# A change to a kernel

A Trainium2 kernel in raw Bass for eight cores. Each change is traced through the code before it is run; then its result is given, and at the end why.

## The reference

~~~python
import math
import jax, jax.numpy as jnp
from jax import lax
import numpy as np
D_MODEL = 2048
BATCH = 8
SEQ = 2048
DEPTH = 1
CHUNK = 64
N_META = 16
E_CONV = D_MODEL // 2
E_SSM = D_MODEL // 2
CONV_WIDTH = 31
SSM_GROUP = 16
SSM_STATE = 64
N_SSM_GROUPS = E_SSM // SSM_GROUP
NORM_EPS = 1e-6
LN_EPS = 1e-5
DT_MIN = 1e-3
DT_MAX = 1e-1
IN_SPLITS = (E_CONV, E_CONV, E_CONV, E_SSM, E_SSM, D_MODEL, D_MODEL)
IN_WIDTH = sum(IN_SPLITS)
kernel_name = "gated_conformer_s5_hybrid_block"
def _rmsnorm(x, gain):
    x32 = x.astype(jnp.float32)
    y = x32 * lax.rsqrt(jnp.mean(x32 * x32, axis=-1, keepdims=True) + NORM_EPS)
    return (y * gain.astype(jnp.float32)).astype(x.dtype)
def _layernorm(x, gain, bias):
    x32 = x.astype(jnp.float32)
    mu = jnp.mean(x32, axis=-1, keepdims=True)
    var = jnp.mean(jnp.square(x32 - mu), axis=-1, keepdims=True)
    y = (x32 - mu) * lax.rsqrt(var + LN_EPS)
    return (y * gain.astype(jnp.float32) + bias.astype(jnp.float32)).astype(x.dtype)
def _split_columns(p):
    idx = np.cumsum(IN_SPLITS)[:-1].tolist()
    return jnp.split(p, idx, axis=-1)
def _conformer_conv(v, g, z, dw_w, dw_b, ln_g, ln_b):
    a = v * jax.nn.sigmoid(g)
    a = lax.conv_general_dilated(
        a, dw_w.astype(a.dtype), window_strides=(1,),
        padding=[(CONV_WIDTH - 1, 0)],
        dimension_numbers=("NWC", "WIO", "NWC"),
        feature_group_count=E_CONV) + dw_b
    a = _layernorm(a, ln_g, ln_b)
    a = jax.nn.silu(a)
    return a * jax.nn.silu(z)
def _s5_scan(u, lam_re, lam_im, log_step, b_re, b_im, c_re, c_im, d_skip):
    bsz, L, _ = u.shape
    u32 = u.astype(jnp.float32).reshape(bsz, L, N_SSM_GROUPS, SSM_GROUP)
    lam = lax.complex(jnp.minimum(lam_re.astype(jnp.float32), -1e-4),
                      lam_im.astype(jnp.float32))
    step = jnp.exp(log_step.astype(jnp.float32))[:, None]
    lam_bar = jnp.exp(lam * step)
    b_mat = lax.complex(b_re.astype(jnp.float32), b_im.astype(jnp.float32))
    b_bar = ((lam_bar - 1.0) / lam)[..., None] * b_mat
    bu = jnp.einsum("gph,blgh->blgp", b_bar, u32.astype(jnp.complex64))
    a = jnp.broadcast_to(lam_bar, bu.shape)
    def combine(left, right):
        a_l, b_l = left
        a_r, b_r = right
        return a_r * a_l, a_r * b_l + b_r
    _, states = lax.associative_scan(combine, (a, bu), axis=1)
    c_mat = lax.complex(c_re.astype(jnp.float32), c_im.astype(jnp.float32))
    y = jnp.real(jnp.einsum("ghp,blgp->blgh", c_mat, states))
    y = y + d_skip.astype(jnp.float32).reshape(N_SSM_GROUPS, SSM_GROUP) * u32
    return y.reshape(bsz, L, E_SSM).astype(u.dtype)
def setup_inputs(seed: int = 0) -> dict:
    key = jax.random.key(seed)
    ks = jax.random.split(key, 24)
    f32 = jnp.float32
    nrm = lambda k, shape, scale: jax.random.normal(k, shape, f32) * scale
    n_idx = jnp.arange(SSM_STATE, dtype=f32)
    lam_re = -0.5 + 0.01 * jax.random.normal(ks[10], (N_SSM_GROUPS, SSM_STATE), f32)
    lam_im = math.pi * n_idx[None, :] + 0.01 * jax.random.normal(ks[11], (N_SSM_GROUPS, SSM_STATE), f32)
    log_step = jax.random.uniform(ks[12], (N_SSM_GROUPS,), f32,
                                  math.log(DT_MIN), math.log(DT_MAX))
    return {
        "x": nrm(ks[0], (BATCH, SEQ, D_MODEL), 1.0),
        "meta": nrm(ks[1], (N_META, D_MODEL), 1.0),
        "norm_g": 1.0 + nrm(ks[2], (D_MODEL,), 0.01),
        "w_in": nrm(ks[3], (D_MODEL, IN_WIDTH), D_MODEL ** -0.5),
        "b_gate": nrm(ks[4], (2 * D_MODEL,), 0.01),
        "dw_w": nrm(ks[5], (CONV_WIDTH, 1, E_CONV), CONV_WIDTH ** -0.5),
        "dw_b": nrm(ks[6], (E_CONV,), 0.01),
        "ln_g": 1.0 + nrm(ks[7], (E_CONV,), 0.01),
        "ln_b": nrm(ks[8], (E_CONV,), 0.01),
        "w_conv": nrm(ks[9], (E_CONV, D_MODEL), E_CONV ** -0.5),
        "lam_re": lam_re,
        "lam_im": lam_im,
        "log_step": log_step,
        "b_re": nrm(ks[13], (N_SSM_GROUPS, SSM_STATE, SSM_GROUP), (2 * SSM_GROUP) ** -0.5),
        "b_im": nrm(ks[14], (N_SSM_GROUPS, SSM_STATE, SSM_GROUP), (2 * SSM_GROUP) ** -0.5),
        "c_re": nrm(ks[15], (N_SSM_GROUPS, SSM_GROUP, SSM_STATE), (2 * SSM_STATE) ** -0.5),
        "c_im": nrm(ks[16], (N_SSM_GROUPS, SSM_GROUP, SSM_STATE), (2 * SSM_STATE) ** -0.5),
        "d_skip": nrm(ks[17], (E_SSM,), 1.0),
        "w_glu": nrm(ks[18], (E_SSM, E_SSM), E_SSM ** -0.5),
        "b_glu": nrm(ks[19], (E_SSM,), 0.01),
        "w_ssm": nrm(ks[20], (E_SSM, D_MODEL), E_SSM ** -0.5),
        "w_out": nrm(ks[21], (D_MODEL, D_MODEL), D_MODEL ** -0.5),
        "final_g": 1.0 + nrm(ks[22], (D_MODEL,), 0.01),
    }
def reference(x, meta, norm_g, w_in, b_gate, dw_w, dw_b, ln_g, ln_b, w_conv,
              lam_re, lam_im, log_step, b_re, b_im, c_re, c_im, d_skip,
              w_glu, b_glu, w_ssm, w_out, final_g):
    bsz = x.shape[0]
    h = jnp.concatenate(
        [jnp.broadcast_to(meta[None].astype(x.dtype), (bsz, N_META, D_MODEL)), x], axis=1)
    for _ in range(DEPTH):
        xn = _rmsnorm(h, norm_g)
        proj = jnp.einsum("bld,de->ble", xn, w_in)
        v_c, g_c, z_c, u_s, z_s, gl_c, gl_s = _split_columns(proj)
        y_c = _conformer_conv(v_c, g_c, z_c, dw_w, dw_b, ln_g, ln_b)
        y_s = _s5_scan(u_s, lam_re, lam_im, log_step, b_re, b_im, c_re, c_im, d_skip)
        y_s = jax.nn.gelu(y_s)
        y_s = y_s * jax.nn.sigmoid(jnp.einsum("ble,ef->blf", y_s, w_glu) + b_glu)
        y_s = y_s * jax.nn.silu(z_s)
        gate_c = jax.nn.sigmoid(gl_c + b_gate[:D_MODEL])
        gate_s = jax.nn.sigmoid(gl_s + b_gate[D_MODEL:])
        merged = (gate_c * jnp.einsum("ble,ed->bld", y_c, w_conv)
                  + gate_s * jnp.einsum("ble,ed->bld", y_s, w_ssm))
        h = h + jnp.einsum("bld,de->ble", merged, w_out)
    out = _rmsnorm(h, final_g)
    return out[:, N_META:, :]
~~~

## The kernel

This version passes the check below. Parts that the changes do not touch are left out, as marked.

~~~python
import heapq
import math
from contextlib import ExitStack
import numpy as np
import concourse.bass as bass
import concourse.mybir as mybir
from concourse.bass_utils import run_bass_kernel_spmd
F32 = mybir.dt.float32
BF16 = mybir.dt.bfloat16
AF = mybir.ActivationFunctionType
ALU = mybir.AluOpType
D = 2048
SEQ = 2048
NM = 16
L = SEQ + NM
# ... lines 16 to 21 left out
NORM_EPS = 1e-6
# ... lines 23 to 35 left out
class Buf:
    __slots__ = ("ivs", "ov", "lw", "rd", "psum", "before")
    registry = {}
    def __init__(self, *ivs, psum=False):
        self.ivs, self.psum, self.lw, self.rd, self.before = ivs, psum, [], [], None
        self.ov = [self]
        seen = {id(self)}
        for (r, lo, hi) in ivs:
            lst = Buf.registry.setdefault(r, [])
            for (l2, h2, o) in lst:
                if l2 < hi and lo < h2 and id(o) not in seen:
                    seen.add(id(o))
                    self.ov.append(o)
                    o.ov.append(self)
            lst.append((lo, hi, self))
# ... lines 51 to 53 left out
class Sched:
# ... lines 55 to 57 left out
        self.src = {}
        self.order = {e: [] for e in self.ENG}
    def op(self, eng, fns, dur, reads=(), writes=(), prio=50, dsrc=None, nbytes=0, margin=0.0, after=(),
           tab=None, parts=()):
        o = Op()
        o.eng, o.dur, o.prio, o.dsrc, o.nbytes, o.margin = eng, dur, prio, dsrc, nbytes, margin
        o.fns = fns if isinstance(fns, list) else [fns]
        o.seq, o.tab = len(self.ops), tab
        deps = {}
        for b in reads:
            for v in b.ov:
                for p in v.lw:
                    deps[p.seq] = p
                if v.psum:
                    for p in v.rd:
                        if p.eng != eng:
                            deps[p.seq] = p
        for b in writes:
            for v in b.ov:
                for p in v.lw:
                    deps[p.seq] = p
                for p in v.rd:
                    deps[p.seq] = p
        for b in parts:
            if b.before is None or b.rd:
                b.before = {p.seq: p for v in b.ov for p in v.lw + v.rd}
                b.lw, b.rd = [], []
            else:
                for v in b.ov:
                    if v is not b:
                        b.before.update((p.seq, p) for p in v.lw + v.rd)
            deps.update(b.before)
        for p in after:
            deps[p.seq] = p
        for b in reads:
            b.rd.append(o)
        for b in writes:
            b.lw, b.rd, b.before = [o], [], None
        for b in parts:
            b.lw.append(o)
        o.deps = [p for p in deps.values() if p is not o]
        self.ops.append(o)
        return o
# ... lines 101 to 254 left out
    def resolve(self, sems):
        self.esrc = {e: Src(sems(e)) for e in self.ENG if e != "sp"}
# ... lines 257 to 259 left out
        for _, o in self.log:
# ... lines 261 to 276 left out
            for s, (v, p) in sorted(need.items(), key=lambda kv: -kv[1][1].seq):
                if kn.get(s, 0) >= v:
                    continue
                waits.append((s.sem, v))
# ... lines 281 to 297 left out
            self.prog[e].append((waits, o, sig))
    def emit(self, name, eng):
        for waits, o, sig in self.prog[name]:
            for sem, v in waits:
                eng.wait_ge(sem, v)
# ... lines 303 to 307 left out
def build():
    nc = bass.Bass("TRN2", target_bir_lowering=False)
    Buf.registry = {}
    S = Sched()
# ... lines 312 to 315 left out
    final_g = din("final_g", [D])
# ... lines 317 to 322 left out
    w_out = din("w_out", [2, 128, 16384])
# ... lines 324 to 333 left out
    m_scr = scratch("m_scr", [16, 128, 1024])
    es = ExitStack()
    with es:
        def sb(name, cols, dt):
            return es.enter_context(nc.sbuf_tensor(name, [128, cols], dt))
        XM = sb("XM", 16 * L, BF16)
        CY = sb("CY", 32768, BF16)
        WS = sb("WS", 16384, BF16)
        ST = sb("ST", 22320, BF16)
# ... lines 343 to 346 left out
        ps2 = [es.enter_context(nc.psum_tensor(f"ps{i}", [128, 1024], F32)) for i in range(4)]
        ps = [ps2[j // 2][:, (j % 2) * 512:(j % 2 + 1) * 512] for j in range(8)]
        psB = [Buf(psum=True) for _ in range(8)]
        def sems(name):
            return es.enter_context(nc.semaphore("s_" + name))
        def view(region, lo, nbytes, dt=BF16):
            ap = REG[region][:, lo // 2:(lo + nbytes) // 2] if region != "SM" else REG[region][:, lo // 4:(lo + nbytes) // 4]
            if region != "SM" and dt is F32:
                ap = ap.bitcast(F32)
            return ap
        def tile(region, lo, nbytes, dt=BF16):
            return view(region, lo, nbytes, dt), Buf((region, lo, lo + nbytes))
        def act(out_, in_, func, bias=0.0, scale=1.0, accum=None, n=512, reads=(), writes=(), **kw):
            kw["tab"] = {AF.Sqrt: "sqrt", AF.Exp: "exp", AF.Ln: "exp", AF.Sin: "silu", AF.Tanh: "silu", AF.Silu: "silu",
                         AF.Sigmoid: "sigmoid", AF.Gelu_apprx_tanh: "gelu"}.get(func)
            if accum is None:
                f = lambda e: e.activation(out=out_, in_=in_, func=func, bias=bias, scale=scale)
            else:
                f = lambda e: e.activation(out=out_, in_=in_, func=func, bias=bias, scale=scale, accum_out=accum)
            return S.op("act", f, 0.22 + n / 1200.0, reads, writes, **kw)
        def tt(out_, in0, in1, op, n=512, rate=0.96, reads=(), writes=(), eng="dve", **kw):
            d = 0.15 + n / (rate * 1000.0) if eng == "dve" else 0.3 + n * 2.2e-3
            return S.op(eng, lambda e: e.tensor_tensor(out=out_, in0=in0, in1=in1, op=op), d, reads, writes, **kw)
        def ts(out_, in0, s1, s2, op0, op1=None, n=512, rate=0.96, reads=(), writes=(), eng="dve", **kw):
            d = 0.15 + n / (rate * 1000.0)
            if op1 is None:
                f = lambda e: e.tensor_scalar(out=out_, in0=in0, scalar1=s1, scalar2=None, op0=op0)
            else:
                f = lambda e: e.tensor_scalar(out=out_, in0=in0, scalar1=s1, scalar2=s2, op0=op0, op1=op1)
            return S.op(eng, f, d, reads, writes, **kw)
        def stt(out_, in0, scalar, in1, op0, op1, n=512, reads=(), writes=(), **kw):
            return S.op("dve", lambda e: e.scalar_tensor_tensor(out=out_, in0=in0, scalar=scalar, in1=in1, op0=op0,
                                                                op1=op1), 0.15 + n / 960.0, reads, writes, **kw)
        def cp(eng, out_, in_, n=512, rate=0.96, reads=(), writes=(), **kw):
# ... lines 381 to 383 left out
        def recip(out_, in_, n, reads, writes, **kw):
            return S.op("dve", lambda e: e.reciprocal(out=out_, in_=in_), 0.15 + n * 6.7e-3, reads, writes, **kw)
        def mms(lst, n, reads, writes, **kw):
            def mk(a):
                if len(a) == 5:
                    return lambda e: e.matmul(a[0], a[1], a[2], start=a[3], stop=a[4])
                return lambda e: e.matmul(a[0], a[1], a[2], start=a[3], stop=a[4], tile_position=a[5])
            return S.op("pe", [mk(a) for a in lst], len(lst) * max(n / 2400.0 + 0.003, 0.11), reads, writes, **kw)
        def transposes(lst, reads, writes, **kw):
            def mk(a):
                return lambda e: e.transpose(a[0], a[1], a[2])
            return S.op("pe", [mk(a) for a in lst], len(lst) * 0.117, reads, writes, **kw)
        def dma(q, pairs, src, nbytes, reads=(), writes=(), packets=0, store=False, **kw):
            def mk(o, i):
                return lambda e: e.dma_start(out=o, in_=i, allow_slow_non_contiguous=True)
            op = S.op(q, [mk(o, i) for o, i in pairs], (0.45 if q == "sp" else 0.55) * len(pairs), reads, writes,
                      dsrc=src, nbytes=nbytes, **kw)
            pk = packets or 128
            size = nbytes / pk
            op.weight = max(15.0, (0.0394 if q == "pool" else 0.0388) * size if size > 700 else 28.0 if size > 400 else 15.0)
            op.work = pk * op.weight / 16000.0
            op.store = store
            return op
        sm_o = [0]
        def smt(n):
            lo = sm_o[0]
            sm_o[0] += 4 * n
            assert sm_o[0] <= 3072, sm_o[0]
            return tile("SM", lo, 4 * n, F32)
# ... lines 413 to 415 left out
        jp, jpB = tile("ST", 0, 512, F32)
        jf, jfB = tile("ST", 512, 512, F32)
        jg, jgB = tile("ST", 1024, 512, F32)
# ... lines 419 to 424 left out
        PAR = {}
# ... lines 426 to 433 left out
            return tile("CY", lo, nbytes, dt)
# ... lines 435 to 452 left out
        pieces = [tile("ST", o_piece + i * PIECE, PIECE) for i in range(NPIECE)]
        piece_n = [0]
        cpiece = [tile("ST", o_piece + i * PCB, PCB) for i in range(NPC_)]
# ... lines 456 to 467 left out
        Lre, LreB = tile("ST", o_pw, 64 * POWN * 4, F32)
        Lim, LimB = tile("ST", o_pw + 64 * POWN * 4, 64 * POWN * 4, F32)
        wsl = [tile("WS", i * 4096, 4096) for i in range(8)]
        def wload(slot, src_ap, prio, n=2048, k=16, **kw):
# ... lines 472 to 475 left out
        XMv = XM[:, :].rearrange("p (k t) -> p k t", k=16)
# ... lines 477 to 488 left out
        P_MAIN = 40
        def proj(wv, wB, lc, rhs, n, xb, bank, prio=P_MAIN, nk=16, halves=2):
# ... lines 491 to 501 left out
            return tile("ST", lo, 4 * n, F32)
# ... lines 503 to 511 left out
        ts(sgn, sg0, 64.0, None, ALU.is_ge, n=1, reads=(sg0B,), writes=(sgnB,), prio=P5)
# ... lines 513 to 519 left out
        ts(mk1, mk0, MAGIC, MAGIC, ALU.add, ALU.subtract, n=16, reads=(mk0B,), writes=(mk1B,), prio=P5)
        tt(mask16, mk0, mk1, ALU.is_equal, n=16, reads=(mk0B, mk1B), writes=(maskB,), prio=P5)
        s5p, s5pB = tile("ST", o_t + 512, 768, F32)
# ... lines 523 to 528 left out
        def powers(aft):
# ... lines 530 to 534 left out
            t2, t2B = s5t(64)
# ... lines 536 to 547 left out
            MG, MGB = tile("ST", o_y + 2560, 4352, F32)
            kt, ktB = tile("ST", o_c, 4 * POWN, F32)
# ... lines 550 to 582 left out
        XQ = [[tile("CY", i * CHB + q * (CHB // 4), CHB // 4, F32) for q in range(4)] for i in range(3)]
        o_sq = 3 * CHB
        sqt = [tile("CY", o_sq + i * (CHB // 4), CHB // 4, F32) for i in range(2)]
        part, partB = tile("CY", o_sq + CHB // 2, 16 * NC, F32)
        ssm = [tile("CY", o_sq + CHB // 2 + 16 * NC + i * 8 * NC, 8 * NC, F32) for i in range(1)] * 2
        rst = [tile("ST", o_y + i * 4 * NC, 4 * NC, F32) for i in range(2)]
        assert o_sq + CHB // 2 + 24 * NC <= 65536
        ones_f, onesfB = tile("ST", o_t, 512, F32)
# ... lines 591 to 597 left out
        def x_load(j):
            for q in range(4):
                t, b = XQ[j % 3][q]
                eng = "act" if j == 0 and q % 2 else "sp"
# ... lines 602 to 606 left out
        def x_chunk(j):
            px = 2 + j / 100
            bk = 2 + j % 4
            if j < 2:
                for q in range(4):
                    t, b = XQ[j % 3][q]
                    s_, sB = sqt[q % 2]
# ... lines 614 to 619 left out
            else:
                for q in range(4):
                    t, b = XQ[j % 3][q]
                    s_, sB = (part, partB) if q == 0 else sqt[q % 2]
# ... lines 624 to 630 left out
            r_, rB = rst[j % 2]
# ... lines 632 to 658 left out
        ths = [tile("ST", o_th + i * 4 * NC, 4 * NC, F32) for i in range(3)]
# ... lines 660 to 662 left out
        def wnext(i, prio, ahead=None):
# ... lines 664 to 685 left out
        def u(m):
            wv, wB, _ = wnext(m, 28, 2)
# ... lines 688 to 698 left out
        for _, j, m in sorted((max(t_j[j] + 6, t_m[m]), j, m) for j in range(8) for m in range(4)):
# ... lines 700 to 705 left out
            return tile("CY", lo, nbytes, dt)
# ... lines 707 to 722 left out
        KSs = [tile("ST", o_k + i * 960, 960) for i in range(2)]
        Y2 = [tile("ST", o_y + i * 4096, 4096) for i in range(2)]
# ... lines 725 to 733 left out
        def s5_mats(m):
# ... lines 735 to 740 left out
            bc, bcB = bcp[m % 2]
# ... lines 742 to 745 left out
            kw = dict(n=128, prio=P5B)
# ... lines 747 to 802 left out
        def s5_block(m):
# ... lines 804 to 813 left out
            for gp in range(4):
                tb, tbB = tabs[gp % 2]
                t4 = tb.rearrange("p (g b c) -> p g b c", g=2, b=2)
# ... lines 817 to 829 left out
                for gg in range(2):
                    g = 2 * gp + gg
                    G = 8 * m + g
                    pv, pB, _ = pair()
                    mms([(pv[:, 0, 0:257], V3[:, g, :], u3[:, g, 0:257], True, True),
                         (pv[:, 1, 0:257], Vs3[:, g, :], u3[:, g, 0:257], True, True)], 257, (VB, VsB, u2B), pB, prio=10)
                    t_, tB = gt[g % 2]
                    t3 = t_.rearrange("p (b c) -> p b c", b=2)
                    v_, vB = gv[g % 2]
# ... lines 839 to 855 left out
        A2 = [tile("ST", o_x + i * 4160, 4160) for i in range(2)]
        c2_, c2B_ = tile("ST", o_c, 4096)
        TZ = [tile("WS", 24576 + i * 2560, 2560) for i in range(3)]
        CB_t = [tile("CY", m * 4096, 4096) for m in range(8)]
        YS_t = [tile("CY", 32768 + m * 4096, 4096) for m in range(8)]
        cscB = [Buf() for _ in range(8)]
        tz_n = [0]
        def conv(m):
# ... lines 864 to 868 left out
            for gp in range(4):
# ... lines 870 to 879 left out
                for gg in range(2):
                    g = 2 * gp + gg
                    act(c3[:, g, :], ps[bk][:, gg * 256:gg * 256 + 256], AF.Identity, scale=0.5,
                        bias=PAR["dwb"][:, 8 * m + g:8 * m + g + 1], n=256, reads=(psB[bk], psmB), parts=(c2B_,),
# ... lines 884 to 907 left out
        for mm in range(16):
            wv, wB, _ = wload(mm % 4, w_main[24 + mm], 31)
# ... lines 910 to 920 left out
        mean = [tile("ST", 6144 + n * 2048, 2048, F32) for n in range(4)]
        rstd = [tile("ST", 14336 + n * 2048, 2048, F32) for n in range(4)]
        sq, sqB = tile("ST", 22528, 8192)
        sq3 = sq.rearrange("p (m t) -> p m t", m=8)
        lnt = [tile("ST", 30720 + i * 2048, 2048, F32) for i in range(3)]
# ... lines 926 to 946 left out
        zr = [tile("ST", 36864 + i * 2048, 2048) for i in range(3)]
        zr_n = [0]
        zr += [tile("ST", 8192 + i * 2048, 2048) for i in range(7)]
# ... lines 950 to 956 left out
        for h in range(2):
            for m in range(8):
                z_, zB = z_load(8 + m, h, PL)
                for n in (2 * h, 2 * h + 1):
# ... lines 961 to 963 left out
                    tt(l_, c_, mean[n][0], ALU.subtract, reads=(CBq[m][n], mean[n][1]), writes=(lB,), prio=PL)
                    tt(l_, l_, rstd[n][0], ALU.mult, reads=(lB, rstd[n][1]), writes=(lB,), prio=PL)
                    act(l_, l_, AF.Silu, bias=PAR["lnb"][:, m:m + 1], scale=PAR["lng"][:, m:m + 1], reads=(lB, psmB),
# ... lines 967 to 971 left out
        for m in range(0, 8, 2):
            S.op("act", [lambda e, a=YS_t[i][0]: e.activation(out=a, in_=a, func=AF.Gelu_apprx_tanh) for i in (m, m + 1)], 3.9,
                 (YS_t[m][1], YS_t[m + 1][1]), (YS_t[m][1], YS_t[m + 1][1]), prio=14.5, tab="gelu", after=(lne,))
        gg = [tile("ST", 22528 + i * 1024, 1024) for i in range(8)]
        bgh, bghB = smt(8)
        ts(bgh, PAR["bglu"], 0.5, None, ALU.mult, n=8, reads=(psmB,), writes=(bghB,), prio=20)
        wg = []
        for i in range(8):
            t, b = tile("WS", 16384 + i * 2048, 2048)
            dma("pool", [(t, w_glu[i])], f"wg{i}", 128 * 4096, (), (b,), prio=32)
            wg.append((t.rearrange("p (k n) -> p k n", k=8), b))
        for n in range(4):
            h = n // 2
            for m in range(8):
                wv, wB = wg[m]
                bk = main_bank()
                proj(wv, wB, 0, lambda k: YSv[:, k, n * 512:(n + 1) * 512], 512,
                     [YSq[k][n] for k in range(8)], bk, nk=8, halves=1)
                act(gg[m][0], ps[bk], AF.Tanh, scale=0.5, bias=bgh[:, m:m + 1], reads=(psB[bk], bghB), writes=(gg[m][1],),
                    prio=3)
            for m in range(8):
                stt(YSv[:, m, n * 512:(n + 1) * 512], gg[m][0], 1.0, YSv[:, m, n * 512:(n + 1) * 512], ALU.add, ALU.mult,
                    reads=(YSq[m][n], gg[m][1]), writes=(YSq[m][n],), prio=4)
            if n % 2:
                for m in range(8):
# ... lines 997 to 1007 stand in the diff
        all_n = [0]
        def any_bank():
            b = all_n[0] % 8
            all_n[0] += 1
            return b
        gst_n = [0]
        def gslot():
            gst_n[0] += 1
            return gst[(gst_n[0] - 1) % 7]
        T3, T2, T4 = [view("ST", lo, 8192).rearrange("p (k t) -> p k t", k=8) for lo in (30720, 0, 8192)]
        TB = [[Buf(("ST", lo + i * 4096, lo + i * 4096 + 4096)) for i in range(2)] for lo in (30720, 0, 8192)]
        def xq(n, q):
            v = XMv[:, 4 * q:4 * q + 4, 2 * n * NC:(2 * n + 2) * NC].rearrange("p k (j c) -> p k j c", j=2)[:, :, :, 2:NC]
            return v, [XB[2 * n][q], XB[2 * n + 1][q]]
        def token_sums(h):
            n0, n1 = 2 * h, 2 * h + 1
            t4 = lambda t, i: t[:, 4 * i:4 * i + 4, :].rearrange("p k (j c) -> p k j c", j=2)
            kw = dict(n=2048, rate=1.92, prio=4.5)
            for i in range(2):
                (b11, r11), (b12, r12), (b21, r21), (b22, r22) = xq(n0, i), xq(n1, i), xq(n0, 2 + i), xq(n1, 2 + i)
                tt(t4(T3, i), b22, b12, ALU.subtract, reads=r22 + r12, writes=(TB[0][i],), **kw)
            for i in range(2):
                (b11, r11), (b12, r12), (b21, r21), (b22, r22) = xq(n0, i), xq(n1, i), xq(n0, 2 + i), xq(n1, 2 + i)
                tt(t4(T2, i), t4(T3, i), b11, ALU.add, reads=r11 + [TB[0][i]], writes=(TB[1][i],), **kw)
            for i in range(2):
                (b11, r11), (b12, r12), (b21, r21), (b22, r22) = xq(n0, i), xq(n1, i), xq(n0, 2 + i), xq(n1, 2 + i)
                tt(b12, b12, b11, ALU.subtract, reads=r11 + r12, writes=r12, **kw)
            for i in range(2):
                (b11, r11), (b12, r12), (b21, r21), (b22, r22) = xq(n0, i), xq(n1, i), xq(n0, 2 + i), xq(n1, 2 + i)
                tt(t4(T4, i), b21, t4(T2, i), ALU.subtract, reads=r21 + [TB[1][i]], writes=(TB[2][i],), **kw)
        marks = []
        gset = []
        for i in range(2):
            lo = 16384 * i
            w = [tile("WS", lo + 4096 * e, 4096) for e in range(3)]
            v = [t.rearrange("p (k n) -> p k n", k=16) for t, _ in w]
            hb = [[Buf(("WS", lo + 4096 * e + 2048 * u_, lo + 4096 * e + 2048 * u_ + 2048)) for u_ in range(2)] for e in range(2)]
            sums = [tile("WS", lo + 12288 + 2048 * e, 2048) for e in range(2)]
            gset.append((v, [b for _, b in w], hb, [t.rearrange("p (k n) -> p k n", k=8) for t, _ in sums], [b for _, b in sums]))
        def product(bk, wv, wB, rhs, rB, first):
            def mk(k):
                return lambda e: e.matmul(ps[bk], wv[:, k, :], rhs(k), start=first and k == 0, stop=k == 7, skip_group_check=True)
            return S.op("pe", [mk(k) for k in range(8)], 8 * 0.2157, [wB] + rB, (psB[bk],), prio=P_MAIN)
# ... lines 1051 to 1057 stand in the diff
            dma("sp", [(m_scr[j][:, q * 512:q * 512 + 512], mt)], f"ms{(2 * j + q) % 4}", 128 * 1024, (mB,), (mscB[j][q],), prio=5,
                store=True)
        def branch(h, j, q, br_, g, b3, brB):
            n = 2 * h + q
            sv, sB = ((CBv, CBq), (YSv, YSq))[br_]
            bk = any_bank()
            proj(b3[:, br_ * 8:br_ * 8 + 8, :], brB, 0, lambda k: sv[:, k, n * 512:(n + 1) * 512], 512,
                 [sB[k][n] for k in range(8)], bk, nk=8, halves=1)
            stt(g[0], ps[bk], 1.0 - 0.5 * br_, g[0], ALU.mult, ALU.mult, reads=(psB[bk], g[1]), writes=(g[1],), prio=3)
        def gate(g, src, sB, br_, j):
            act(g[0], src, AF.Sigmoid, bias=PAR["bgate"][:, 16 * br_ + j:16 * br_ + j + 1], reads=(sB, psmB), writes=(g[1],), prio=3)
        for h in range(2):
            n0, n1 = 2 * h, 2 * h + 1
            for j in range(16):
                t_ = 16 * h + j
                (wc, ws_, b3), (wcB, wsB, brB), ((wc0B, wc1B), (ws0B, ws1B)), (s1, s2), (s1B, s2B) = gset[t_ % 2]
                for e, src in ((0, w_main[40 + 2 * j]), (1, w_main[41 + 2 * j]), (2, w_br[j])):
                    dma("pool", [((wc, ws_, b3)[e], src.rearrange("p (k n) -> p k n", k=16))], f"g{t_ % 2}{e}", 128 * 2048 * 4, (),
                        ((wcB, wsB, brB)[e],), prio=33)
                if j == 0:
                    for q in range(2):
                        n = 2 * h + q
                        gs = []
                        for br_, (wv, wB) in enumerate(((wc, wcB), (ws_, wsB))):
                            bk = any_bank()
                            proj(wv, wB, 0, rt(n), 512, xrt(n), bk)
                            g = gslot()
                            gate(g, ps[bk], psB[bk], br_, j)
                            gs.append(g)
# ... lines 1087 to 1090 left out
                    continue
                kw = dict(n=1024, rate=1.92, prio=8)
                a11, a12, a21, a22 = wc[:, 0:8, :], wc[:, 8:16, :], ws_[:, 0:8, :], ws_[:, 8:16, :]
# ... lines 1094 to 1096 left out
                ba, bb, bc = any_bank(), any_bank(), any_bank()
# ... lines 1098 to 1105 left out
                tt(gc0[0], ps[bb], gc0[0], ALU.add, reads=(psB[bb], gc0[1]), writes=(gc0[1],), prio=3)
                gate(gc0, gc0[0], gc0[1], 0, j)
                product(ba, s2, s2B, tk(T2), TB[1], False)
                cp("act", gc1[0], ps[ba], reads=(psB[ba],), writes=(gc1[1],), prio=2.5)
                product(bc, s1, s1B, xk(n1, 0), rq(n1, 0), True)
                product(ba, a21, ws0B, tk(T3), TB[0], False)
                cp("act", gs1[0], ps[ba], reads=(psB[ba],), writes=(gs1[1],), prio=2.5)
                tt(gs1[0], ps[bc], gs1[0], ALU.add, reads=(psB[bc], gs1[1]), writes=(gs1[1],), prio=3)
                gate(gs1, gs1[0], gs1[1], 1, j)
                branch(h, j, 0, 0, gc0, b3, brB)
                product(ba, a22, ws1B, tk(T4), TB[2], False)
                gate(gs0, ps[ba], psB[ba], 1, j)
                branch(h, j, 1, 1, gs1, b3, brB)
                product(bc, a12, wc1B, xk(n1, 1), rq(n1, 1), False)
                tt(gc1[0], ps[bc], gc1[0], ALU.add, reads=(psB[bc], gc1[1]), writes=(gc1[1],), prio=3)
                gate(gc1, gc1[0], gc1[1], 0, j)
                branch(h, j, 0, 1, gs0, b3, brB)
                merge(h, j, 0, gc0, gs0)
                branch(h, j, 1, 0, gc1, b3, brB)
                merge(h, j, 1, gc1, gs1)
        CYk = CY[:, :].rearrange("p (k t) -> p k t", k=16)
        WOv = [CYk[:, :, 0:1024], XMv[:, :, 1032:2056]]
        WOB = []
        for n in range(4):
            rs = []
            for q in range(4):
                if n < 2:
                    rs.append(Buf(*[("CY", k * 4096 + n * 1024, k * 4096 + n * 1024 + 1024) for k in range(4 * q, 4 * q + 4)]))
                else:
                    lo = 1032 + (n - 2) * 512
                    rs.append(Buf(*[("XM", (k * L + lo) * 2, (k * L + lo + 512) * 2) for k in range(4 * q, 4 * q + 4)]))
            WOB.append(rs)
        for n in range(4):
            src = w_out[n // 2].rearrange("p (k t) -> p k t", k=16)[:, :, (n % 2) * 512:(n % 2) * 512 + 512]
            for q in range(4):
# ... lines 1141 to 1268 stand in the diff
        for _, o in S.log:
            if o.dsrc is not None:
                last[id(o.ev[0])] = o.ev
        with nc.allow_non_contiguous_dma(reason="small parameter layouts"):
            with nc.Block() as block:
                @block.sync
                def _(e):
                    S.emit("sp", e)
                    for src, v in last.values():
                        e.wait_ge(src.sem, v)
                @block.tensor
                def _(e):
                    S.emit("pe", e)
                @block.scalar
                def _(e):
                    S.emit("act", e)
                @block.vector
                def _(e):
                    S.emit("dve", e)
                @block.gpsimd
                def _(e):
                    S.emit("pool", e)
    nc._sched = S
    return nc
def lay_out(p):
# ... lines 1294 to 1336 left out
    bc = np.stack([np.concatenate(a, 0) for a in ((br, bi), (bi, br), (cr, ci), (ci, cr))])
# ... lines 1338 to 1366 left out
~~~

## The check

Each version is built for the chip and then run in the instruction-level simulator with its race detector on. The run must end, and the outputs must be finite and agree with the reference within bounds. A version can fail by a data race, a semaphore race, a deadlock, NaN or inf, wrong values, a read of memory that it has not written, or a refusal by the build. The simulator fills memory that was never written with NaN and refuses most reads of bytes that still belong to an earlier tile. The race detector takes semaphore waits and drains, with what follows from them, as order. Queue order serves between TensorE's matmuls and transposes, except in the row-tile case below; on another engine it does not order a compute instruction's write after an earlier compute instruction's read, whatever the distance. It also counts as data races, when nothing orders them, two engines on one PSUM bank and 32-partition quadrant, reads included; two matmuls from different row tiles of one tiling mode into one bank and quadrant; and two Pool instructions in which different Q7 cores both read or both write the same 16 partitions, the cores being counted from each operand's start partition. A wait on an engine's compute instruction covers its earlier compute instructions. Most reads of SBUF or PSUM bytes last written under another tensor's name are refused, padding included.

## Change 1, to the kernel above

~~~diff
--- before.py
+++ after.py
@@ -997,11 +997,8 @@
                     z_, zB = z_load(m, h, 4)
                     ys = YSv[:, m, h * 1024:(h + 1) * 1024]
                     zm = tt(ys, ys, z_, ALU.mult, n=1024, rate=1.92, reads=(YSq[m][n - 1], YSq[m][n], zB), writes=(YSq[m][n - 1], YSq[m][n]), prio=4)
-        MG0 = ST[:, 0:16384].rearrange("p (k t) -> p k t", k=16)
-        MGv = [MG0, XMv[:, :, 0:1024]]
-        MGB_ = [[[Buf((("ST", j * 2048 + q * 1024, j * 2048 + q * 1024 + 1024) if h == 0 else
-                       ("XM", j * L * 2 + q * 1024, j * L * 2 + q * 1024 + 1024))) for q in range(2)] for j in range(16)]
-                for h in range(2)]
+        MGx = XMv[:, :, 0:1024]
+        MGB_ = [[Buf(("XM", j * L * 2 + q * 1024, j * L * 2 + q * 1024 + 1024)) for q in range(2)] for j in range(16)]
         mscB = [[Buf() for _ in range(2)] for _ in range(16)]
         mst = [tile("ST", 38912 + i * 1024, 1024) for i in range(4)]
         gst = [tile("ST", lo, 2048, F32) for lo in (22528, 24576, 26624, 28672, 16384, 18432, 20480)]
@@ -1051,7 +1048,7 @@
         def merge(h, j, q, g0, g1):
             (a, aB), (b, bB) = g0, g1
             if h:
-                marks.append(tt(MGv[1][:, j, q * 512:q * 512 + 512], a, b, ALU.add, reads=(aB, bB), writes=(MGB_[1][j][q],), prio=3))
+                marks.append(tt(MGx[:, j, q * 512:q * 512 + 512], a, b, ALU.add, reads=(aB, bB), writes=(MGB_[j][q],), prio=3))
                 return
             mt, mB = mst[(2 * j + q) % 4]
             tt(mt, a, b, ALU.add, reads=(aB, bB), writes=(mB,), prio=3)
@@ -1141,128 +1138,201 @@
                 dma("pool", [(WOv[n // 2][:, 4 * q:4 * q + 4, (n % 2) * 512:(n % 2) * 512 + 512], src[:, 4 * q:4 * q + 4, :])],
                     f"wo{n}{q}", 128 * 4 * 512 * 4, (), (WOB[n][q],), prio=34, packets=512,
                     after=(marks[2 + 3 * (4 * n + q)],) if n < 2 else ())
-        fg, fgB = tile("ST", 32768, 8192, F32)
-        dma("sp", [(fg, final_g.partition_broadcast(128))], "fg", 128 * 8192, (), (fgB,), prio=6)
+        fg, fgB = tile("WS", 24576, 8192, F32)
+        fg4 = fg.rearrange("p (n t) -> p n t", n=4)
+        dma("sp", [(fg, final_g.partition_broadcast(128))], "fg", 128 * 8192, (), (fgB,), prio=6.5)
         CYf = CY[:, :].bitcast(F32).rearrange("p (k t) -> p k t", k=16)
         ht = []
+        v_ = view("ST", 38912, 4096, F32).rearrange("p (n t) -> p n t", n=2)
+        ht.append((v_, Buf(("ST", 38912, 43008)), [Buf(("ST", 38912 + 2048 * u_, 40960 + 2048 * u_)) for u_ in range(2)]))
         for i in range(8):
-            if i < 4:
-                v_, b_ = tile("WS", i * 8192, 8192, F32)
-                ht.append((v_.rearrange("p (n t) -> p n t", n=4), b_))
-            else:
-                k0 = (i - 4) * 4
-                ht.append((CYf[:, k0:k0 + 4, 512:1024], Buf(*[("CY", (k0 + n) * 4096 + 2048, (k0 + n) * 4096 + 4096)
-                                                             for n in range(4)])))
-        jk = [tile("ST", 40960 + i * 1024, 1024) for i in range(2)]
-        fst = []
-        for i in range(8):
-            v_, b_ = smt(8)
-            fst.append((v_, b_))
+            iv = [("CY", (2 * i + u_) * 4096 + 2048, (2 * i + u_) * 4096 + 4096) for u_ in range(2)]
+            ht.append((CYf[:, 2 * i:2 * i + 2, 512:1024], Buf(*iv), [Buf(v) for v in iv]))
+        jk = [tile("ST", 36864 + i * 1024, 1024) for i in range(2)]
+        jk_n = [0]
+        fst = [smt(8) for _ in range(8)]
         xp = x.rearrange("(c j) d -> j c d", j=8)
         op_ = out.rearrange("(c j) d -> j c d", j=8)
-        blocks = [(j % 8, hf) for j in range(4, 12) for hf in range(2)]
-        def o_load(i):
-            j, hf = blocks[i]
-            v_, b_ = ht[i % 8]
-            dma("sp", [(v_, xp[j, 128 * hf:128 * hf + 128, :].rearrange("c (n t) -> c n t", n=4))], f"ht{i % 8}",
-                128 * 8192, (), (b_,), prio=6)
-        def o_mm(i, n):
-            j, hf = blocks[i]
-            h = j // 4
-            v_, b_ = ht[i % 8]
-            c0 = (j % 4) * 256 + 128 * hf
+        A_ = []
+        for c in range(4):
+            A_.append([[(MGx[:, 8 * kh:8 * kh + 8, c * 256 + hf * 128:c * 256 + hf * 128 + 128],
+                         Buf(*[("XM", (k * L + c * 256 + hf * 128) * 2, (k * L + c * 256 + hf * 128 + 128) * 2)
+                               for k in range(8 * kh, 8 * kh + 8)])) for kh in range(2)] for hf in range(2)])
+        So = [[(lambda tb: (tb[0].rearrange("p (k n) -> p k n", k=8), tb[1]))(tile("ST", 24576 + 6144 * i + 2048 * e, 2048))
+               for e in range(3)] for i in range(2)]
+        To = []
+        for reg, lo in (("ST", 0), ("WS", 0)):
+            t_ = [view(reg, lo + 8192 * e, 8192).rearrange("p (k t) -> p k t", k=8) for e in range(3)]
+            tb_ = [[Buf((reg, lo + 8192 * e + 4096 * i, lo + 8192 * e + 4096 * i + 4096)) for i in range(2)] for e in range(3)]
+            To.append((t_, tb_))
+        def wo(n, k):
+            return WOv[n // 2][:, k, (n % 2) * 512:(n % 2) * 512 + 512]
+        def out_sums(g):
+            n0, n1 = 2 * g, 2 * g + 1
+            (t3, t2, t4), (t3B, t2B, t4B) = To[g]
+            wq = lambda n, q: WOv[g][:, 4 * q:4 * q + 4, (n % 2) * 512:(n % 2) * 512 + 512]
+            kw = dict(n=2048, rate=1.92, prio=4.5)
+            cut = lambda t, i: t[:, 4 * i:4 * i + 4, :]
+            for i in range(2):
+                tt(cut(t3, i), wq(n1, 2 + i), wq(n1, i), ALU.subtract, reads=(WOB[n1][2 + i], WOB[n1][i]), writes=(t3B[i],), **kw)
+            for i in range(2):
+                tt(cut(t2, i), cut(t3, i), wq(n0, i), ALU.add, reads=(t3B[i], WOB[n0][i]), writes=(t2B[i],), **kw)
+            for i in range(2):
+                tt(wq(n1, i), wq(n1, i), wq(n0, i), ALU.subtract, reads=(WOB[n0][i],), writes=(WOB[n1][i],), **kw)
+            for i in range(2):
+                tt(cut(t4, i), wq(n0, 2 + i), cut(t2, i), ALU.subtract, reads=(t2B[i], WOB[n0][2 + i]), writes=(t4B[i],), **kw)
+        ht_n = [0]
+        held = {}
+        def o_load(p, hf, g):
+            i = ht_n[0] % 9
+            ht_n[0] += 1
+            held[p, hf, g] = i
+            j = (p + 4) % 8
+            dma("sp", [(ht[i][0], xp[j, 128 * hf:128 * hf + 128, 1024 * g:1024 * g + 1024].rearrange("c (n t) -> c n t", n=2))],
+                f"ht{i}", 128 * 4096, (), (ht[i][1],), prio=6)
+        def hv(p, hf, n):
+            v, _, b = ht[held[p, hf, n // 2]]
+            return v[:, n % 2, :], b[n % 2]
+        def o_add(p, hf, n, bk):
+            v, b = hv(p, hf, n)
+            tt(v, ps[bk], v, ALU.add, reads=(psB[bk], b), writes=(b,), prio=3)
+        def o_square(p, hf, n):
+            v, b = hv(p, hf, n)
+            s_, sB = fst[(2 * p + hf) % 8]
+            jk_n[0] += 1
+            jt, jB = jk[jk_n[0] % 2]
+            act(jt, v, AF.Square, accum=s_[:, n:n + 1], reads=(b,), writes=(jB, sB), prio=3)
+        def o_mms(p, hf, n, bk, lo=0, hi=512):
+            c = p % 4
+            for kh in range(2):
+                a, aB = A_[c][hf][kh]
+                mms([(ps[bk][:, 0:hi - lo], a[:, k, :], wo(n, 8 * kh + k)[:, lo:hi], kh == 0 and k == 0, kh == 1 and k == 7)
+                     for k in range(8)], hi - lo, WOB[n][2 * kh:2 * kh + 2] + [aB], (psB[bk],), prio=P_MAIN)
+        def o_plain(p, hf, n):
             bk = any_bank()
-            for hh in range(2):
-                mms([(ps[bk], MGv[h][:, k, c0:c0 + 128], WOv[n // 2][:, k, (n % 2) * 512:(n % 2) * 512 + 512], k == 0,
-                      k == 15) for k in range(8 * hh, 8 * hh + 8)], 512,
-                    WOB[n][2 * hh:2 * hh + 2] + [MGB_[h][k][(j % 4) // 2] for k in range(8 * hh, 8 * hh + 8)], (psB[bk],), prio=P_MAIN)
-            tt(v_[:, n, :], ps[bk], v_[:, n, :], ALU.add, reads=(psB[bk], b_), writes=(b_,), prio=3)
-            s_, sB = fst[i % 8]
-            jt, jB = jk[n % 2]
-            act(jt, v_[:, n, :], AF.Square, accum=s_[:, n:n + 1], reads=(b_,), writes=(jB, sB), prio=3)
-        def o_last(i):
-            j, hf = blocks[i]
-            v_, b_ = ht[i % 8]
-            s_, sB = fst[i % 8]
-            fg4 = fg.rearrange("p (n t) -> p n t", n=4)
+            o_mms(p, hf, n, bk)
+            o_add(p, hf, n, bk)
+            o_square(p, hf, n)
+        def o_rows(p):
+            (a11, b11), (a12, b12), (a21, b21), (a22, b22) = A_[p % 4][0] + A_[p % 4][1]
+            (s1, s1B), (s2, s2B), (s4, s4B) = So[p % 2]
+            kw = dict(n=1024, rate=1.92, prio=5)
+            tt(s1, a21, a22, ALU.add, reads=(b21, b22), writes=(s1B,), **kw)
+            tt(s2, s1, a11, ALU.subtract, reads=(s1B, b11), writes=(s2B,), **kw)
+            tt(a21, a11, a21, ALU.subtract, reads=(b11, b21), writes=(b21,), **kw)
+            tt(s4, a12, s2, ALU.subtract, reads=(b12, s2B), writes=(s4B,), **kw)
+        def o_quad(p, g):
+            n0, n1 = 2 * g, 2 * g + 1
+            (a11, b11), (a12, b12), (a21, b21), (a22, b22) = A_[p % 4][0] + A_[p % 4][1]
+            (s1, s1B), (s2, s2B), (s4, s4B) = So[p % 2]
+            (t3, t2, t4), (t3B, t2B, t4B) = To[g]
+            ba, bb, bc = any_bank(), any_bank(), any_bank()
+            def prod(bk, a, aB, rhs, rB, first):
+                def mk(k):
+                    return lambda e: e.matmul(ps[bk], a[:, k, :], rhs(k), start=first and k == 0, stop=k == 7, skip_group_check=True)
+                S.op("pe", [mk(k) for k in range(8)], 8 * 0.2157, [aB] + rB, (psB[bk],), prio=P_MAIN)
+            w_ = lambda n, kh: (lambda k: wo(n, 8 * kh + k))
+            t_ = lambda t: (lambda k: t[:, k, :])
+            prod(ba, a11, b11, w_(n0, 0), WOB[n0][0:2], True)
+            o_add(p, 0, n0, ba)
+            prod(bb, a12, b12, w_(n0, 1), WOB[n0][2:4], True)
+            o_add(p, 0, n0, bb)
+            o_square(p, 0, n0)
+            prod(ba, s2, s2B, t_(t2), t2B, False)
+            o_add(p, 0, n1, ba)
+            prod(bc, s1, s1B, w_(n1, 0), WOB[n1][0:2], True)
+            prod(ba, a21, b21, t_(t3), t3B, False)
+            o_add(p, 1, n1, ba)
+            o_add(p, 1, n1, bc)
+            o_square(p, 1, n1)
+            prod(ba, a22, b22, t_(t4), t4B, False)
+            o_add(p, 1, n0, ba)
+            o_square(p, 1, n0)
+            prod(bc, s4, s4B, w_(n1, 1), WOB[n1][2:4], False)
+            o_add(p, 0, n1, bc)
+            o_square(p, 0, n1)
+        def o_fin(p, hf):
+            j = (p + 4) % 8
+            s_, sB = fst[(2 * p + hf) % 8]
+            tt(s_[:, 4:6], s_[:, 0:2], s_[:, 2:4], ALU.add, n=2, reads=(sB,), writes=(sB,), prio=3)
+            tt(s_[:, 6:7], s_[:, 4:5], s_[:, 5:6], ALU.add, n=1, reads=(sB,), writes=(sB,), prio=3)
+            act(s_[:, 6:7], s_[:, 6:7], AF.Sqrt, bias=NORM_EPS, scale=1.0 / D, n=1, reads=(sB,), writes=(sB,), prio=3)
+            recip(s_[:, 7:8], s_[:, 6:7], 1, (sB,), (sB,), prio=3)
+            for g in range(2):
+                i = held[p, hf, g]
+                v, b, _ = ht[i]
+                stt(v, v, s_[:, 7:8], fg4[:, 2 * g:2 * g + 2, :], ALU.mult, ALU.mult, n=1024, reads=(b, sB, fgB), writes=(b,), prio=4)
+                dma("sp", [(op_[j, 128 * hf:128 * hf + 128, 1024 * g:1024 * g + 1024].rearrange("c (n t) -> c n t", n=2), v)],
+                    f"ht{i}", 128 * 4096, (b,), (), prio=5)
+        def o_last(p, hf):
+            j = (p + 4) % 8
+            s_, sB = fst[(2 * p + hf) % 8]
             dst = op_[j, 128 * hf:128 * hf + 128, :].rearrange("c (n t) -> c n t", n=4)
-            h, c0 = j // 4, (j % 4) * 256 + 128 * hf
             parts = [(0, 0, 512), (1, 0, 512), (2, 0, 512), (3, 0, 256), (3, 256, 512)]
-            bs, sbs = [Buf() for _ in parts], [Buf() for _ in parts]
+            vs = [hv(p, hf, n)[0][:, lo:hi] for n, lo, hi in parts]
+            bs = [hv(p, hf, 0)[1], hv(p, hf, 1)[1], hv(p, hf, 2)[1], hv(p, hf, 3)[1], Buf()]
+            sbs = [Buf() for _ in parts]
             pre, preB = smt(4)
-            for p, (n, lo, hi) in enumerate(parts):
+            for n in range(2):
+                tt(vs[n], vs[n], fg4[:, n, :], ALU.mult, reads=(bs[n], fgB), writes=(bs[n],), prio=4.2)
+            tt(pre[:, 0:1], s_[:, 0:1], s_[:, 1:2], ALU.add, n=1, reads=(sB,), writes=(preB,), prio=3)
+            for q in range(2, 5):
+                n, lo, hi = parts[q]
                 bk = any_bank()
-                vp, w = v_[:, n, lo:hi], hi - lo
-                for hh in range(2):
-                    mms([(ps[bk][:, 0:w], MGv[h][:, k, c0:c0 + 128], WOv[n // 2][:, k, (n % 2) * 512 + lo:(n % 2) * 512 + hi],
-                          k == 0, k == 15) for k in range(8 * hh, 8 * hh + 8)], w,
-                        WOB[n][2 * hh:2 * hh + 2] + [MGB_[h][k][(j % 4) // 2] for k in range(8 * hh, 8 * hh + 8)], (psB[bk],),
-                        prio=P_MAIN)
-                tt(vp, ps[bk][:, 0:w], vp, ALU.add, n=w, reads=(psB[bk], b_), writes=(bs[p],), prio=3)
-                jt, jB = jk[p % 2]
-                act(jt[:, 0:w], vp, AF.Square, accum=s_[:, p:p + 1], n=w, reads=(bs[p],), writes=(jB, sbs[p]), prio=3)
-                if p < 3:
-                    tt(vp, vp, fg4[:, n, :], ALU.mult, reads=(bs[p], fgB), writes=(bs[p],), prio=4)
-                if p == 1:
-                    tt(pre[:, 0:1], s_[:, 0:1], s_[:, 1:2], ALU.add, n=1, reads=sbs[0:2], writes=(preB,), prio=3)
-                elif p == 2:
+                o_mms(p, hf, n, bk, lo, hi)
+                w = hi - lo
+                tt(vs[q], ps[bk][:, 0:w], vs[q], ALU.add, n=w, reads=(psB[bk], bs[min(q, 3)]), writes=(bs[q],), prio=3)
+                jk_n[0] += 1
+                jt, jB = jk[jk_n[0] % 2]
+                act(jt[:, 0:w], vs[q], AF.Square, accum=s_[:, q:q + 1], n=w, reads=(bs[q],), writes=(jB, sbs[q]), prio=3)
+                if q == 2:
+                    tt(vs[q], vs[q], fg4[:, n, :], ALU.mult, reads=(bs[q], fgB), writes=(bs[q],), prio=4)
                     tt(pre[:, 1:2], pre[:, 0:1], s_[:, 2:3], ALU.add, n=1, reads=(preB, sbs[2]), writes=(preB,), prio=3)
-                elif p == 3:
+                elif q == 3:
                     tt(pre[:, 0:1], pre[:, 1:2], s_[:, 3:4], ALU.add, n=1, reads=(preB, sbs[3]), writes=(preB,), prio=3)
                     ts(pre[:, 2:3], pre[:, 0:1], 1.0 / D, NORM_EPS, ALU.mult, ALU.add, n=1, reads=(preB,), writes=(preB,),
                        prio=3)
             act(s_[:, 6:7], s_[:, 4:5], AF.Sqrt, bias=pre[:, 2:3], scale=1.0 / D, n=1, reads=(sbs[4], preB), writes=(sB,),
                 prio=3)
             recip(s_[:, 7:8], s_[:, 6:7], 1, (sB,), (sB,), prio=3)
-            for p in (3, 4):
-                n, lo, hi = parts[p]
-                vp = v_[:, n, lo:hi]
-                stt(vp, vp, s_[:, 7:8], fg4[:, n, lo:hi], ALU.mult, ALU.mult, n=hi - lo, reads=(bs[p], sB, fgB), writes=(bs[p],),
-                    prio=3)
+            for q in (3, 4):
+                n, lo, hi = parts[q]
+                stt(vs[q], vs[q], s_[:, 7:8], fg4[:, n, lo:hi], ALU.mult, ALU.mult, n=hi - lo, reads=(bs[q], sB, fgB),
+                    writes=(bs[q],), prio=3)
             for n, eng in ((0, "act"), (1, "act"), (2, "dve")):
-                vp = v_[:, n, :]
                 if eng == "act":
-                    act(vp, vp, AF.Copy, scale=s_[:, 7:8], reads=(bs[n], sB), writes=(bs[n],), prio=3)
+                    act(vs[n], vs[n], AF.Copy, scale=s_[:, 7:8], reads=(bs[n], sB), writes=(bs[n],), prio=3)
                 else:
-                    ts(vp, vp, s_[:, 7:8], None, ALU.mult, reads=(bs[n], sB), writes=(bs[n],), prio=4)
-            dma("sp", [(dst[:, 3, :], v_[:, 3, :])], "hl3", 128 * 2048, (bs[3], bs[4]), (), prio=5)
+                    ts(vs[n], vs[n], s_[:, 7:8], None, ALU.mult, reads=(bs[n], sB), writes=(bs[n],), prio=4)
+            dma("sp", [(dst[:, 3, :], hv(p, hf, 3)[0])], "hl3", 128 * 2048, (bs[3], bs[4]), (), prio=5)
             for n, eng in ((0, "act"), (2, "sp"), (1, "act")):
-                dma(eng, [(dst[:, n, :], v_[:, n, :])], f"hl{n}", 128 * 2048, (bs[n],), (), prio=5)
-        def o_fin(i):
-            j, hf = blocks[i]
-            v_, b_ = ht[i % 8]
-            s_, sB = fst[i % 8]
-            tt(s_[:, 4:6], s_[:, 0:2], s_[:, 2:4], ALU.add, n=2, reads=(sB,), writes=(sB,), prio=3)
-            tt(s_[:, 6:7], s_[:, 4:5], s_[:, 5:6], ALU.add, n=1, reads=(sB,), writes=(sB,), prio=3)
-            act(s_[:, 6:7], s_[:, 6:7], AF.Sqrt, bias=NORM_EPS, scale=1.0 / D, n=1, reads=(sB,), writes=(sB,), prio=3)
-            recip(s_[:, 7:8], s_[:, 6:7], 1, (sB,), (sB,), prio=3)
-            stt(v_, v_, s_[:, 7:8], fg.rearrange("p (n t) -> p n t", n=4), ALU.mult, ALU.mult, n=2048,
-                reads=(b_, sB, fgB), writes=(b_,), prio=4)
-            dma("sp", [(op_[j, 128 * hf:128 * hf + 128, :].rearrange("c (n t) -> c n t", n=4), v_)], f"ht{i % 8}",
-                128 * 8192, (b_,), (), prio=5)
-        FIRST = 8
-        for i in range(8):
-            o_load(i)
-        for q in range(4):
-            dma("sp", [(MG0[:, 4 * q:4 * q + 4, :], m_scr[4 * q:4 * q + 4].rearrange("k p t -> p k t"))], f"mg{q}", 128 * 8192,
-                [b for k in range(4 * q, 4 * q + 4) for b in mscB[k]], [b for k in range(4 * q, 4 * q + 4) for b in MGB_[0][k]],
-                prio=7, packets=512)
-        for i in range(FIRST):
-            for n in range(2):
-                o_mm(i, n)
-        for i in range(FIRST):
-            for n in range(2, 4):
-                o_mm(i, n)
-            o_fin(i)
-            if i + 8 < 16:
-                o_load(i + 8)
-        for i in range(FIRST, 15):
-            for n in range(4):
-                o_mm(i, n)
-            o_fin(i)
-            if i + 8 < 16:
-                o_load(i + 8)
-        o_last(15)
+                dma(eng, [(dst[:, n, :], vs[n])], f"hl{n}", 128 * 2048, (bs[n],), (), prio=5)
+        seq = [(0, 0), (1, 0), (2, 0), (0, 1), (1, 1), (2, 1)] + [(p, g) for p in range(3, 8) for g in range(2)]
+        out_sums(0)
+        out_sums(1)
+        for p, g in seq:
+            for hf in range(2):
+                o_load(p, hf, g)
+            if g == 0 and p:
+                o_rows(p)
+            if p == 0 or (p, g) == (7, 1):
+                for hf in range(2):
+                    if (p, hf) == (7, 1):
+                        o_last(p, hf)
+                        continue
+                    for n in (2 * g, 2 * g + 1):
+                        o_plain(p, hf, n)
+                    if g:
+                        o_fin(p, hf)
+            else:
+                o_quad(p, g)
+                if g:
+                    for hf in range(2):
+                        o_fin(p, hf)
+            if g and p < 4:
+                c = p
+                dma("sp", [(MGx[:, :, c * 256:c * 256 + 256], m_scr[:, :, c * 256:c * 256 + 256].rearrange("k p t -> p k t"))],
+                    f"mg{c}", 128 * 8192, [b for k in range(16) for b in mscB[k]], [b for v in A_[c] for _, b in v], prio=7, packets=2048)
         S.schedule()
         S.resolve(sems)
         last = {}
~~~

### Trace

1. Hunks in order.
   - Hunk 1: `MG0`/`MGv` (ST 0..32768) go. `MGx = XMv[:, :, 0:1024]` stays, and `MGB_` becomes one list over XM.
   - Hunk 2: `merge` for h=1 writes `MGx` under `MGB_[j][q]`. The h=0 path still stores to `m_scr`.
   - Hunk 3, memory: `fg` moves to WS 24576..32768. `ht` has nine 4096-byte slots (ST 38912, and eight in CY). `jk` is at ST 36864. `A_` gives row blocks of XM, `So` is three sums per parity at ST 24576..36864, and `To` is three sums per g at ST 0..24576 and WS 0..24576.
   - Hunk 3, code: `out_sums`, `o_rows`, `o_quad` (banks `ba`, `bb`, `bc`), `o_plain`, `o_fin`, `o_last`, a new `seq` loop, and `mg{c}` reloads from `m_scr`.

2. Space and overlap. ST has 22320*2 = 44640 bytes and the last ST slot ends at 43008. `To[0]` ends at 24576, `So` at 36864, `jk` at 38912, `ht[0]` at 43008, so they are disjoint. WS has 32768 bytes: `To[1]` ends at 24576 and `fg` at 32768. In each 4096-byte stripe of CY, `WOB` for n<2 takes bytes 0..2048 and `ht` takes 2048..4096. Old users of these bytes (`gset`, `mst`, `gst`, CB/YS tiles) are ordered by `for v in b.ov`, because each new `Buf` names its interval.

3. Is the `ht` rotation safe with nine slots? Loads take slots 0,1 for (0,0), 2,3 for (1,0), 4,5 for (2,0), 6,7 for (0,1), and 8,0 for (1,1). Slot 0 belonged to (p=0, hf=0, g=0), whose `o_fin` was emitted in the (0,1) trip. Then (2,1) takes 1,2 and (3,0) takes 3,4, whose owners (1,1,g0) and (2,0,g0) finished in the (1,1) and (2,1) trips. (3,1) takes 5,6, both finished. The `held` entries never point at a slot taken over early, and the whole-slot `Buf` overlaps its two halves, so a load waits for every half user.

4. The seven-product algebra. With `a11,a12` the hf=0 rows and `a21,a22` the hf=1 rows, `o_rows` gives s1 = A21+A22, s2 = s1-A11, a21 := A11-A21, s4 = A12-s2. `out_sums` gives t3 = B22-B12, t2 = t3+B11, B12 := B12-B11, t4 = B21-t2. In `o_quad`:
   - (0,n0) receives A11·B11 and A12·B21.
   - (0,n1) receives A11·B11+s2·t2, then bank `bc` = s1·(B12-B11)+s4·B22.
   - (1,n1) receives `ba` after a21·t3, plus s1·(B12-B11).
   - (1,n0) receives `ba` after a22·t4.

   These four are the right block products, so the quad path is algebraically sound on its own.

5. PSUM in `o_quad`. `ba` is started only by `prod(ba, a11, ..., True)` and later products have start False. The Trainium skill's PSUM page says a matmul without `first_mm` adds where the bit is set, and that a synchronised read mid-group is allowed. The DVE read in `o_add` sits between PE writes of the same `psB[ba]`. The `for p in v.rd` loop under writes makes the next product wait for it. The three banks come from consecutive `any_bank()` calls, so they differ. This closes.

6. Reload of A. After (p,1) with p<4, `mg{c}` writes `A_[c]` and reads all `mscB`. `m_scr` [16,128,1024] sliced to 256 tokens matches `MGx[:, :, c*256:c*256+256]`. p=4..7 gives j=0..3, the h=0 tokens; p=0..3 gives j=4..7, the h=1 tokens kept in XM. The in-place a21 of p=3 is overwritten by the reload before p=7. This closes too.

7. Which form of the operands do the plain paths see? Does `o_plain` at p=0 read the original weights? Program order is `out_sums(0)`, `out_sums(1)`, then the loop. `out_sums(0)` has n0=0, n1=1 and issues `tt(wq(n1, i), wq(n1, i), wq(n0, i), ALU.subtract, ..., writes=(WOB[n1][i],))` for i=0,1. That replaces k=0..7 of column block 1 by B12-B11. The first trip (0,0) calls `o_plain(0, hf, 1)`. `o_mms` multiplies `A_[0][hf][0]` by `wo(1, k)` for k=0..7 with reads `WOB[1][0:2]`. Its dependency is the last writer of those bufs, which is the subtract. No reordering by priority can pass that edge, so the product is A1·(B12-B11)+A2·B22 instead of A1·B12+A2·B22.

8. Could the host layout compensate? `w_out` keeps its layout, `lay_out` has no hunk, and the old `o_mm` multiplied the same view plainly. Nothing in the printed lines restores B12. Trip (0,1) repeats this with n=3, after `out_sums(1)` changed `WOB[3][0:2]`.

9. Last trip (7,1). `o_rows(7)` ran at (7,0) and wrote a21 := A11-A21 in `A_[3][1][0]`. Then `o_plain(7, 0, 3)` uses the altered B12. `o_last(7, 1)` calls `o_mms` for n=2 and n=3 with hf=1, so its kh=0 operand is A11-A21, and for n=3 the weights are altered as well. Columns n=2 of 128 tokens and n=3 of 256 tokens are wrong here.

10. Other points in `o_last`. `s_` columns 2..4 are written under fresh `sbs`, but the `vs[q]` adds they wait for come on DVE after the slot's earlier statistics. `bs[4]` has no interval, yet the q=4 add reads `bs[3]`. No uninitialised read appears: slot loads fill `v` before each add, and `s_[:, 0:2]` comes from the quad of (7,0). Lines of `schedule` are left out and are not judged.

11. Size of the error. At p=0 all 256 tokens of the block have columns 512..1023 and 1536..2047 off by merged(first half)·B11, a term as large as half of the true branch contribution added to x. It is finite and far above bf16 rounding, and the row statistic shifts as well. The exact bound is not printed.

12. Weighing. The layout, slot rotation, bank use and reload are closed by tracked `Buf` edges. The certain fault, on every schedule, is that plain products consume the in-place differences at p=0 and at (7,1). The run should end cleanly with finite but wrong outputs.

Verdict before the run: it gives wrong values (chance of passing: 3 in 100).

### Result

The version gave wrong values.

~~~text
output 0 (8, 2048, 2048): relative error 7.873e-02 (under 2e-2 is asked for); farthest at (2, 1099, 1960): -2.079791784286499 for -0.06388328224420547
~~~

## Trying a fix

Steps 7 and 9 found it. Relative error 7.873e-02 exceeds 2e-2; token 1099 (j=3, p=7, hf=1) and column 1960 (n=3) lie in `o_last(7, 1)`. Trip 0 must precede `out_sums`; trip (7,1) needs A21 and B12 restored.

~~~diff
--- before.py
+++ after.py
@@ -1309,6 +1309,4 @@
                 dma(eng, [(dst[:, n, :], vs[n])], f"hl{n}", 128 * 2048, (bs[n],), (), prio=5)
         seq = [(0, 0), (1, 0), (2, 0), (0, 1), (1, 1), (2, 1)] + [(p, g) for p in range(3, 8) for g in range(2)]
-        out_sums(0)
-        out_sums(1)
         for p, g in seq:
             for hf in range(2):
@@ -1317,4 +1315,10 @@
                 o_rows(p)
             if p == 0 or (p, g) == (7, 1):
+                if p:
+                    (a11, b11), (a21, b21) = A_[3][0][0], A_[3][1][0]
+                    tt(a21, a11, a21, ALU.subtract, n=1024, rate=1.92, reads=(b11, b21), writes=(b21,), prio=4.5)
+                    for i in range(2):
+                        w3, w2 = [WOv[1][:, 4 * i:4 * i + 4, o:o + 512] for o in (512, 0)]
+                        tt(w3, w3, w2, ALU.add, n=2048, rate=1.92, reads=(WOB[2][i], WOB[3][i]), writes=(WOB[3][i],), prio=4.5)
                 for hf in range(2):
                     if (p, hf) == (7, 1):
@@ -1325,4 +1329,6 @@
                     if g:
                         o_fin(p, hf)
+                if p == 0:
+                    out_sums(g)
             else:
                 o_quad(p, g)
~~~

Buffer edges put each `out_sums(g)` after the plain products of trip (0,g) and before the first quad of that g. A11-(A11-A21) and (B12-B11)+B11 restore the last trip's operands, and readers wait for both. The restored values carry extra bf16 rounding, small beside 2e-2. No tile is added. A hidden race from the new schedule, or rounding in the quads that the first error masked, remains possible but less likely. Chance of passing: 88 in 100.

The patched version passed the check.

The run confirms the cause: with the new order and both restores the output agrees (not run on a chip). The patch cures the fault and keeps the seven-product scheme. It gives up the exact A21 and B12 in trip (7,1): the difference and the restored value are each rounded to bf16. "Trip 0 must precede `out_sums`" is too broad: trip (0,g) precedes `out_sums(g)`, and `out_sums(0)` now stands before trip (0,1) in program order. "Buffer edges put each `out_sums(g)` after the plain products" is too broad as well: only its in-place subtract is held by an edge from them, while t3, t2 and t4 only read the weights. The restores were not tested alone. The last trip could do without restores if it used `o_quad` with `o_fin` in place of `o_last` (not run).

## Why change 1 failed

The rule comes from the code: `Buf` edges keep program order between conflicting accesses, so a plain product emitted after an in-place difference waits for it and reads the difference. The edges order accesses; they do not know which value a reader means. Before the change no printed line rewrote the `w_out` weights or the merged rows in place, so each plain output product read originals. A chip executing these products would be wrong too (not run).

The trace in hindsight. The trace's forecast was right, by the real cause: steps 7 and 9 decided it.

One size is loose. Step 11 calls the error "a term as large as half of the true branch contribution". The extra term sums 1024 of the 2048 products, so with weights and merged rows of equal scale, and no correlation, it is half the energy and about 0.71 of the norm.

The result settles the bound left open in step 11. Step 8 rested on the left-out `lay_out` body, but the old plain products on the same view support it. Step 10 leaves the schedule unjudged; the patched version's pass shows no race there. Steps 4, 5 and 6 hold on the quad path: the patched version keeps its products, banks and reloads and passes.

To carry over. When a fast-product scheme overwrites its operands with differences in place, list every reader that still needs the original, such as a remaining plain product, and check in program order that it reads either the untouched operand or one that has been restored.
